# A change to a kernel

A Trainium2 kernel in Tile. Each change is traced through the code before it is run; then its result is given, and at the end why.

## The inputs

From the reference program:

~~~python
D_MODEL = 1024
BATCH = 1
SEQ = 256
DEPTH = 1
MEM_LEN = 256
HEAD_DIM = 64
MIX_WIDTH = D_MODEL
DA_WIDTH = MIX_WIDTH // 2
SB_WIDTH = MIX_WIDTH - DA_WIDTH
DA_HEADS = DA_WIDTH // (2 * HEAD_DIM)
DA_V = 2 * HEAD_DIM
SB_HEADS = SB_WIDTH // HEAD_DIM
DA_Q_COLS = DA_HEADS * 2 * HEAD_DIM
DA_K_COLS = DA_HEADS * 2 * HEAD_DIM
DA_V_COLS = DA_HEADS * DA_V
SB_COLS = SB_HEADS * HEAD_DIM
IN_COLS = DA_Q_COLS + DA_K_COLS + DA_V_COLS + 3 * SB_COLS
ROT_DIM = HEAD_DIM // 4
ROPE_THETA = 500000.0
X_HEADS = 4
X_HEAD_DIM = D_MODEL // X_HEADS
D_FF = 4 * D_MODEL
Q_BLOCK = 128
EPS = 1e-6
ROPE_THETA_2 = 10000.0
NORM_EPS = 1e-6
NEG = -1e30
NSA_HEADS = 12
NSA_KV_GROUPS = 3
NSA_HPG = NSA_HEADS // NSA_KV_GROUPS
CMP_BLOCK = 32
CMP_STRIDE = 16
CMP_HIDDEN = 256
SLC_BLOCK = 64
SLC_TOPK = 16
WIN_SIZE = 512
SLC_Q_BLOCK = 64
WIN_Q_BLOCK = 128
DIL_PAIRS = ((128, 1), (512, 4), (2048, 16))
DIL_GROUPS = len(DIL_PAIRS)
DIL_HPG = 4
DIL_HEADS = DIL_GROUPS * DIL_HPG
def setup_inputs(seed=0):
    out = dict(first_inputs(seed))
    for name, value in second_inputs(seed + 1).items():
        if name != "x":
            out[name + "_2"] = value
    return out
def setup_inputs(seed=0):
    import zlib
    import numpy as np
    out = dict(_drawn_inputs(seed))
    spreads = {}
    factors = {'lambda_k1': 3.127,
     'lambda_q2': 3.306,
     'g_subln': 4.834,
     'g_cross': 8.0,
     'g_mem': 8.0,
     'g_mlp': 3.211,
     'norm1_g_2': 7.557,
     'q_norm_a_2': 8.0,
     'k_norm_cmp_2': 8.0,
     'k_norm_slc_2': 8.0,
     'k_norm_win_2': 8.0,
     'cmp_k_pos_2': 5.913,
     'q_norm_b_2': 8.0,
     'k_norm_b_2': 8.0,
     'norm2_g_2': 8.825,
     'cmp_v_pos_2': 6.064}
    for name, (base, spread) in spreads.items():
        noise = np.random.default_rng([zlib.crc32(name.encode()), seed]).standard_normal(out[name].shape)
        drawn = base * np.exp(spread * noise) if base else spread * noise
        out[name] = __import__('jax').numpy.asarray(drawn.astype(out[name].dtype))
    for name, factor in factors.items():
        out[name] = (out[name] * factor).astype(out[name].dtype)
    return out
~~~

## The kernel

This version passes the check below. Parts that the changes do not touch are left out, as marked.

~~~python
import math
from contextlib import ExitStack
import numpy as np
import concourse.bass as bass
import concourse.tile as tile
from concourse import mybir
F32 = mybir.dt.float32
F32R = mybir.dt.float32r
I32 = mybir.dt.int32
AF = mybir.ActivationFunctionType
ALU = mybir.AluOpType
AX = mybir.AxisListType
PSUM = bass.MemoryType.PSUM
P = 128
T = 256
NT = 2
D = 1024
KC = 8
HD = 64
FF = 4096
EPS = 1e-6
BIG = 1e30
NCMP = 15
DA_H = 4
SB_H = 8
X_H = 4
NSA_H = 12
NSA_G = 3
DIL = ((128, 1), (512, 4), (2048, 16))
LAM_INIT = 0.8 - 0.6 * math.exp(-0.3 * 0)
MAIN_SET = "natural_log_exp_and_others"
GAINS = ("g_mix", "g_cross", "g_mem", "g_mlp", "g_final", "norm1_g_2", "norm2_g_2")
HEAD_GAINS = ("q_norm_a_2", "k_norm_slc_2", "k_norm_win_2", "q_norm_b_2", "k_norm_b_2", "k_norm_cmp_2")
WEIGHTS = ("w_in", "w_out", "w_xq", "w_xkv", "w_xo", "w_up", "w_down", "w_in_2", "cmp_k_w1_2", "cmp_k_w2_2",
           "cmp_v_w1_2", "cmp_v_w2_2", "w_o_a_2", "w_o_b_2", "w_out_2", "w_up_2", "w_down_2")
def shape_constants():
# ... lines 37 to 59 left out
    def cs(pos):
        ang = (pos.astype(np.float32)[:, None] * inv2[None, :]).astype(np.float32).astype(np.float64)
        return np.stack([np.cos(ang), np.sin(ang)], 1).astype(np.float32)
    c["rope2"] = np.ascontiguousarray(cs(np.arange(T)).reshape(NT, P, 2, half).transpose(1, 0, 2, 3))
    cc = np.minimum(cend, T - 1)
    c["ropec"] = np.tile(cs(cc), (NSA_G, 1, 1))
# ... lines 66 to 69 left out
def two_pi_pieces():
    rest, out = 2 * math.pi, []
    for _ in range(4):
        e = math.floor(math.log2(rest)) - 6
        p = math.floor(rest / 2.0 ** e) * 2.0 ** e
        out.append(p)
        rest -= p
    out.append(rest)
    return out
FILL_KEYS, FILL_SCORES, FILL_VALUES, FILL_DIL_SCORES, FILL_DIL_VALUES = 4, 1.5, 1, 2, 1
TRANSPOSE_DELAY = 2
LAST_PIECES = ((0, 1), (2, 3), (4, 5), (6,), (7,))
class Filler:
    def __init__(self, *gens):
        self.gens, self.debt = list(gens), 0.0
    def fill(self, work):
        self.debt += work
        while self.debt > 0 and self.gens:
            try:
                self.debt -= next(self.gens[0])
            except StopIteration:
                self.gens.pop(0)
        if not self.gens:
            self.debt = 0.0
    def flush(self):
        self.fill(1e9)
def run(gen):
    for _ in gen:
        pass
PAIR = (slice(0, 64), slice(64, 128))
class Builder:
    def __init__(self, ctx, tc, I, O):
        self.tc, self.nc, self.I, self.O = tc, tc.nc, I, O
        tp = lambda name, bufs, **kw: ctx.enter_context(tc.tile_pool(name=name, bufs=bufs, **kw))
        self.cp = tp("const", 1)
        self.sp = tp("main", 1)
        self.wp = tp("weights", 1)
        self.ps = tp("psum", 1, space=PSUM)
        self.n = 0
        self.dma = None
        self.z_read = []
        self.pt_made = None
    CLASSES = ((32, "c0", 28), (256, "c1", 7), (512, "c2", 7), (816, "c3", 7), (2048, "c8", 8))
    def both(self, i, earlier):
        for e in earlier:
            self.after(i, e, mybir.DependencyClass.Sync)
    def after(self, later, earlier, how=mybir.DependencyClass.NoSync):
        self.tc.add_manual_dep(later.ins, earlier.ins.name, mybir.DependencyInfo(
            how, mybir.DependencyReason.DATA), reason="table order")
    def with_tables(self, name, before, calls):
        nc = self.nc
        pre = nc.scalar.preload_act_table_set(name)
        self.after(pre, before)
        for call in calls:
            i = call()
            self.after(i, pre)
            pre = i
        self.after(nc.scalar.preload_act_table_set(MAIN_SET), pre)
    def t(self, shape, tag, bufs=None, dt=F32, pool=None):
        self.n += 1
        name = f"{tag}_{self.n}"
        if bufs is None:
            n = int(np.prod(shape[1:]))
            _, tag, bufs = next(c for c in self.CLASSES if c[0] >= n)
        return (pool or self.sp).tile(list(shape), dt, name=name, tag=tag, bufs=bufs)
    def G(self, shape=(P, 512)):
        return self.t(shape, "G", 3, pool=self.ps)
    def Z(self, shape=(P, 512)):
        return self.t(shape, "Z", 2, pool=self.ps)
    def X(self, shape=(P, 512)):
        return self.t(shape, "X", 2, pool=self.ps)
    def Oo(self, shape=(P, 512)):
        return self.t(shape, "O", 1, pool=self.ps)
    def const(self, name, shape, dt=F32, src=None, temp=None, eng=None):
        t = self.t(shape, temp, self.NP if temp == "p" else None) if temp else self.cp.tile(
            shape, dt, name="c_" + name)
        i = (eng or self.nc.sync).dma_start(t, self.I[name] if src is None else src)
        if self.dma is not None:
            self.after(i, self.dma)
        return t
    NRAW, NPART, NP = 6, 8, 10
    STEP = 16
    def wunit(self, src, j, n, dmas=1, before=None, hold_lo=None):
        nc = self.nc
        half = -(-j // 2) if n <= 268 or j == 2 else 2
        if j == 6:
            half = 4
        raws = []
        nh = -(-j // half)
        dmas = max(1, dmas // nh)
        for h in range(nh):
            k0, k1 = h * half, min(j, (h + 1) * half)
            raws.append(self.t([P, k1 - k0, n], "wraw", self.NRAW, pool=self.wp))
            for i in range(dmas):
                j0, j1 = k0 + i * (k1 - k0) // dmas, k0 + (i + 1) * (k1 - k0) // dmas
                if before:
                    before(h * dmas + i)
                self.dma = nc.sync.dma_start(raws[h][:, j0 - k0:j1 - k0], src[:, j0:j1])
        parts = {}
        rows, cols = (2, n) if n <= 268 else (1, n // max(1, n // 512))
        for j0 in range(0, j, rows):
            for c0 in range(0, n, cols):
                hi, lo = [self.t([P, 512 + self.STEP], tag, self.NPART, F32R, self.wp)[:, :rows * cols].rearrange(
                    "p (r c) -> p r c", r=rows) for tag in ("whi", "wlo")]
                h = j0 // half
                r = raws[h][:, j0 - h * half:j0 - h * half + rows, c0:c0 + cols]
                nc.scalar.activation(hi, r, AF.Copy)
                i = nc.vector.tensor_tensor(out=lo, in0=r, in1=hi, op=ALU.subtract)
                if hold_lo is not None:
                    self.after(i, hold_lo)
                parts[j0 // rows, c0 // cols] = hi, lo
        def get(k, c0=0, c1=n):
            b = c0 // cols
            return tuple(a[:, k % rows, c0 - b * cols:c1 - b * cols] for a in parts[k // rows, b])
        return get
    def wcols_ahead(self, w, c0):
        nc, n = self.nc, 256
        src = w[:, c0:c0 + n].rearrange("(k p) n -> p k n", p=P)
        raw = []
        for i in range(2):
            raw.append(self.t([P, 4, n], "wraw", self.NRAW, pool=self.wp))
            nc.sync.dma_start(raw[i], src[:, 4 * i:4 * i + 4])
        hi = self.t([P, KC, n], "wbh", dt=F32R)
        lo = self.t([P, KC, n], "wbl", dt=F32R)
        for j in range(0, KC, 2):
            self.split1(hi[:, j:j + 2], lo[:, j:j + 2], raw[j // 4][:, j % 4:j % 4 + 2])
        return lambda k, c0=0, c1=n: (hi[:, k, c0:c1], lo[:, k, c0:c1])
    def wcols(self, w, c0, n=256, dmas=1, before=None):
        return self.wunit(w[:, c0:c0 + n].rearrange("(k p) n -> p k n", p=P), KC, n, dmas, before)
    def wrows(self, w, r0, nr=2, hold_lo=None):
        return self.wunit(w[r0 * P:(r0 + nr) * P, :].rearrange("(k p) n -> p k n", p=P), nr, D, hold_lo=hold_lo)
    def mm3(self, out, w, x, first, last):
        mm = self.nc.tensor.matmul
        mm(out, w[0], x[0], start=first, stop=False, skip_group_check=True)
        mm(out, w[1], x[0], start=False, stop=False, skip_group_check=True)
        mm(out, w[0], x[1], start=False, stop=last, skip_group_check=True)
    def act(self, chunk, gain=None, nk=KC):
        nc = self.nc
        hi = self.t([P, nk, T], "acth", dt=F32R)
        lo = self.t([P, nk, T], "actl", dt=F32R)
        self.split(hi, lo, chunk, gain, range(nk))
        return hi, lo
    def split(self, hi, lo, chunk, gain, ks):
        for k in ks:
            self.split1(hi[:, k], lo[:, k], chunk(k), None if gain is None else gain[:, k:k + 1])
    def split1(self, hi, lo, c, g=None, scale=None):
        nc = self.nc
        if g is None and scale is None:
            nc.scalar.activation(hi, c, AF.Copy)
            return nc.vector.tensor_tensor(out=lo, in0=c, in1=hi, op=ALU.subtract)
        else:
            s = g if g is not None else scale
            nc.scalar.activation(hi, c, AF.Copy, scale=s)
            nc.vector.scalar_tensor_tensor(out=lo, in0=c, scalar=s, in1=hi, op0=ALU.mult, op1=ALU.subtract)
    def gemm_t(self, units, x, outs=None, nm=2, where=None, nk=KC):
        if outs is None:
            outs = []
        outs += [(where or self.G)((P, 2, T)) for _ in units]
        for k in range(nk):
            for u, o in zip(units, outs[-len(units):]):
                for m in range(nm):
                    self.mm3(o[:, m], u(k, m * P, m * P + P), (x[0][:, k], x[1][:, k]),
                             first=(k == 0 and m == 0), last=(k == nk - 1))
                yield 0.327 * nm
    def gemm_n(self, u, x, n, outs, where=None):
# ... lines 235 to 241 left out
        for k in range(KC):
# ... lines 243 to 249 left out
            yield 0.00256 * n
    def acc_new(self, other=False):
        banks = (self.G, self.G, self.G, self.Oo) if other else (self.Z, self.X, self.Z, self.X)
        return [b((P, 2, T)) for b in banks]
    def acc_add(self, acc, w, j, x, first, last, ms=range(KC), late=False):
        if late:
            mm = self.nc.tensor.matmul
            for m in ms:
                wj = w(j, m * P, m * P + P)
                mm(acc[m // 2][:, m % 2], wj[0], x[0], start=(first and m % 2 == 0), stop=False, skip_group_check=True)
                mm(acc[m // 2][:, m % 2], wj[1], x[0], start=False, stop=False, skip_group_check=True)
            for m in ms:
                wj = w(j, m * P, m * P + P)
                mm(acc[m // 2][:, m % 2], wj[0], x[1], start=False, stop=False, skip_group_check=True)
            return
        for m in ms:
            self.mm3(acc[m // 2][:, m % 2], w(j, m * P, m * P + P), x, first=(first and m % 2 == 0), last=last)
    def sumsq(self, x, gain2=None, square=None, whole=False):
        nc = self.nc
        acc = self.t([P, T], "ss")
# ... lines 270 to 288 left out
        return accs if gain2 is None else (accs, [acc2[:, 0], acc2[:, 1]])
    def rsqrt(self, out, in_, scale):
        nc = self.nc
        v = self.t(list(out.shape), "rsv")
        y = self.t(list(out.shape), "rsy")
        nc.vector.tensor_scalar(out=v, in0=in_, scalar1=scale, scalar2=EPS, op0=ALU.mult, op1=ALU.add)
        nc.scalar.activation(y, v, AF.Ln)
        nc.scalar.activation(y, y, AF.Exp, scale=-0.5)
        nc.vector.scalar_tensor_tensor(out=v, in0=v, scalar=-0.5, in1=y, op0=ALU.mult, op1=ALU.mult)
        nc.vector.tensor_tensor(out=v, in0=v, in1=y, op=ALU.mult)
        nc.vector.scalar_tensor_tensor(out=out, in0=v, scalar=1.5, in1=y, op0=ALU.add, op1=ALU.mult)
# ... lines 300 to 318 left out
    def row(self, r, tag, after=None):
        ps = self.Oo()
        d = self.t([P, NT, P], "diag")
        for tt in range(NT):
            self.nc.vector.tensor_scalar(out=d[:, tt], in0=self.ident, scalar1=r[:, tt:tt + 1], scalar2=None,
                                         op0=ALU.mult)
        i = self.nc.tensor.matmul(ps[:, :T], self.ones, d.rearrange("p t q -> p (t q)"), start=True, stop=True)
        if after is not None:
            self.after(i, after)
        out = self.t([P, T], tag)
        self.row_copy = self.nc.scalar.activation(out, ps[:, :T], AF.Copy)
        return out
    def rstd_t(self, acc, n, tag):
        ps = self.Oo()
        self.nc.tensor.matmul(ps[:, :T], self.ones, acc, start=True, stop=True)
        r = self.t([P, T], tag)
        self.rsqrt(r, ps[:, :T], 1.0 / n)
        return r
    def transpose(self, out, in_):
        n = in_.shape[0]
        self.mark = self.nc.tensor.transpose(out, in_, self.ident[:n, :n])
    def setup(self):
        nc, I = self.nc, self.I
        nc.scalar.preload_act_table_set(MAIN_SET)
        self.ones = self.cp.tile([P, P], F32, name="ones")
# ... lines 344 to 354 left out
        self.gsub = self.cp.tile([P, 1], F32, name="gsub")
        nc.vector.tensor_scalar(out=self.gsub, in0=gains[:, 56:57], scalar1=1.0 - LAM_INIT, scalar2=None,
                                op0=ALU.mult)
        self.one = self.cp.tile([P, 1], F32, name="one")
        nc.vector.memset(self.one, 1.0)
        self.zero = self.cp.tile([P, 1, 1], F32, name="zero")
        nc.vector.memset(self.zero, 0.0)
        self.nones = self.cp.tile([P, P], F32, name="nones")
        nc.gpsimd.memset(self.nones, -1.0)
    def setup2(self):
        self.tri = self.const("tri", [P, P])
        self.masks = self.const("masks", [P, 4, 256])
        self.lam()
    def rope1(self):
# ... lines 369 to 371 left out
        posf = self.cp.tile([P, NT], F32, name="posf")
        nc.vector.tensor_copy(posf, pos)
        ang = self.cp.tile([P, NT, 8], F32, name="ang")
        n = self.cp.tile([P, NT, 8], F32, name="angn")
# ... lines 376 to 384 left out
        self.sin1 = self.cp.tile([P, NT, 8], F32, name="sin1")
        self.cos1 = self.cp.tile([P, NT, 8], F32, name="cos1")
# ... lines 387 to 393 left out
    def lam(self):
        nc = self.nc
        v = self.const("lambdas", [P, 4, HD], src=self.I["lambdas"].to_broadcast([P, 4, HD]), temp="lv")
        p = self.t([P, 2, HD], "lamp")
        s = self.cp.tile([P, 2], F32, name="lams")
        self.lamb = self.cp.tile([P, 1], F32, name="lamb")
        nc.vector.tensor_tensor(out=p, in0=v[:, 0:4:2], in1=v[:, 1:4:2], op=ALU.mult)
        nc.vector.tensor_reduce(out=s, in_=p, axis=AX.X, op=ALU.add)
        nc.scalar.activation(s, s, AF.Exp)
        nc.vector.tensor_tensor(out=self.lamb, in0=s[:, 0:1], in1=s[:, 1:2], op=ALU.subtract)
        nc.vector.tensor_scalar(out=self.lamb, in0=self.lamb, scalar1=LAM_INIT, scalar2=None, op0=ALU.add)
# ... lines 405 to 410 left out
        rb = r[:, None, :].to_broadcast([P, 2, T])
# ... lines 412 to 461 left out
    def strict(self, x):
        return self.nc.gpsimd.affine_select(out=x, in_=x, pattern=[[1, P]], compare_op=ALU.is_gt, fill=0.0, base=0,
                                     channel_multiplier=-1)
# ... lines 465 to 492 left out
    def da_transposed(self, qk):
        qT, kT = [], []
        for h in range(DA_H):
            if h % 2 == 0:
                q2, k2 = self.t([P, 2, T], "qT"), self.t([P, 2, T], "kT")
            qT.append(q2[:, h % 2])
            kT.append(k2[:, h % 2])
            self.q_pair_t(qT[h], [qk[:, tt, 2 * h:2 * h + 2] for tt in range(NT)])
            self.k_pair_t(kT[h], [qk[:, tt, 8 + 2 * h:10 + 2 * h] for tt in range(NT)])
        return qT, kT
    def q_pair_t(self, out, ins, where=None):
        ps = (where or self.X)()
        for tt, x in enumerate(ins):
            self.transpose(ps[:, tt * P:(tt + 1) * P], x.rearrange("p a d -> p (a d)"))
        self.nc.scalar.activation(out, ps[:, :T], AF.Copy, scale=-0.125)
    def k_pair_t(self, out, ins, where=None):
        ps = (where or self.X)()
        for tt, x in enumerate(ins):
            self.transpose(ps[:, (1 - tt) * P:(2 - tt) * P], x.rearrange("p a d -> p (a d)"))
        self.nc.scalar.activation(out, ps[:, :T], AF.Copy)
    def scores2(self, q, k):
        mm = self.nc.tensor.matmul
        zs = [self.Z(), self.Z()]
        for rs, z in zip(PAIR, zs):
            i = mm(z[:, 0:256], q[rs, P:T], k[rs, 0:256], start=True, stop=True)
            self.both(i, self.z_read)
        for rs, z in zip(PAIR, zs):
            mm(z[:, 256:384], q[rs, 0:P], k[rs, 128:256], start=True, stop=True)
        return zs
    def pv2(self, po, v0, v1, pts, first, last, made=None):
        mm = self.nc.tensor.matmul
        for a, rs in enumerate(PAIR):
            i = mm(po[rs, P:T], v1[a], pts[a][:, 256:384], start=first, stop=False, skip_group_check=True)
            self.both(i, [made or self.pt_made])
        for a, rs in enumerate(PAIR):
            mm(po[rs], v0[a], pts[a][:, 0:256], start=False, stop=last, skip_group_check=True)
    QS = (slice(0, 256), slice(256, 384))
    def masked_min(self, s, z1, z0, mask, m):
        for i, (z, mk) in enumerate(((z1, mask), (z0, mask[:, 0:P]))):
            r = self.nc.vector.tensor_tensor_reduce(out=s[:, self.QS[i]], in0=z, in1=mk, scale=1.0, scalar=3e38,
                                                    op0=ALU.add, op1=ALU.min, accum_out=m[:, i:i + 1])
        self.z_read = [r]
    def exps(self, s, m, sums):
        for i, sl in enumerate(self.QS):
            self.nc.scalar.activation(s[:, sl], s[:, sl], AF.Exp, scale=-1.0, bias=m[:, i:i + 1],
                                      accum_out=sums[:, i:i + 1])
    def scale_rows(self, p, f):
        a, b = self.QS
        self.nc.vector.tensor_scalar(out=p[:, a], in0=p[:, a], scalar1=f[:, 0:1], scalar2=None, op0=ALU.mult)
        self.nc.scalar.activation(p[:, b], p[:, b], AF.Copy, scale=f[:, 1:2])
    def probs_t(self, p):
        ps = self.X()
        self.transpose(ps[:, 0:P], p[:, 256:384])
        self.transpose(ps[:, P:T], p[:, P:T])
        self.transpose(ps[:, T:T + P], p[:, 0:P])
        pt = self.t([P, 384], "pt", 4)
        self.pt_made = self.nc.scalar.activation(pt, ps[:, :384], AF.Copy)
        return pt
    def pv(self, po, v0, v1, pt, first, last):
        mm = self.nc.tensor.matmul
        mm(po[:, P:T], v1, pt[:, 256:384], start=first, stop=False, skip_group_check=True)
        mm(po, v0, pt[:, 0:256], start=False, stop=last, skip_group_check=True)
# ... lines 555 to 576 left out
        po = self.Oo((P, T))
# ... lines 578 to 599 left out
    def rr(self, ss, tag):
        got = []
        def get():
            if not got:
                r = self.rstd_n([ss], D, tag + "n")
                got.extend((self.row(r, tag), r))
            return got
        return get
    def mem_act(self):
# ... lines 609 to 624 left out
        return (hi, lo), [ss]
    def out_rows(self, wsrc, order, x, first, acc=None, evac=None, hold_lo=None, fin=((0, 1), (2, 3), (4, 5), (6, 7))):
        acc = acc or self.acc_new()
        for i, u in enumerate(order):
# ... lines 629 to 640 left out
    def block1(self):
        nc, I = self.nc, self.I
# ... lines 643 to 647 left out
        yc = lambda k: (y[0][:, k], y[1][:, k])
# ... lines 649 to 651 left out
        F = Filler(self.sb_project(act, 1, rr, sb[1]))
# ... lines 653 to 656 left out
        F = Filler(self.da_project(act, rr()[1], da))
# ... lines 658 to 662 left out
        F = Filler(self.mem_project(mact, self.rr(mss, "mrb"), mk, mv))
# ... lines 664 to 678 left out
        def evac(sl, o):
            nc.vector.tensor_tensor(out=h1[:, sl], in0=o, in1=x[:, sl], op=ALU.add)
# ... lines 681 to 683 left out
        nc, I = self.nc, self.I
# ... lines 685 to 692 left out
        def q_out(u):
            nc.vector.scalar_tensor_tensor(out=q[:, 2 * u:2 * u + 2], in0=outs[u], scalar=-1.0 / 16,
                                           in1=rr()[0][:, None, :].to_broadcast([P, 2, T]), op0=ALU.mult, op1=ALU.mult)
# ... lines 696 to 712 left out
        def evac(sl, a):
            nc.vector.tensor_tensor(out=h2[:, sl], in0=a, in1=h[:, sl], op=ALU.add)
# ... lines 715 to 741 left out
        po = self.Oo((P, 2, T))
# ... lines 743 to 752 left out
        def relu2(u, o):
            s = self.t([P, 2, T], "ma")
            t = self.t([P, 2, T], "mt")
            nc.scalar.activation(t, o, AF.Relu)
            nc.vector.scalar_tensor_tensor(out=s, in0=o, scalar=0.0, in1=t, op0=ALU.max, op1=ALU.mult)
            if u % 2 == 0:
                a["tile"] = self.t([P, 2, 2, 2, T], "mhl", dt=F32R)
            hi, lo = a["tile"][:, u % 2, 0], a["tile"][:, u % 2, 1]
            self.split1(hi, lo, s)
            for j in range(2):
                a[2 * u + j] = hi[:, j], lo[:, j]
# ... lines 764 to 768 left out
        acc = None
# ... lines 770 to 781 left out
    def mlp_residual(self, h, out):
        nc = self.nc
        def finish(sl, acc, r2):
            n = sl.stop - sl.start
            t = self.t([P, n, T], "mt", 2)
            nc.vector.tensor_tensor(out=t, in0=acc, in1=r2[:, None, :].to_broadcast([P, n, T]), op=ALU.mult)
            nc.vector.tensor_tensor(out=out[:, sl], in0=t, in1=h[:, sl], op=ALU.add)
        return finish
    def before_block2(self, u):
        if u == 4:
            self.setup_block2()
        w = self.I["w_in_2"]
        if u == 11:
            self.ahead = [self.wcols_ahead(w, 768)]
        if u == 13:
            self.ahead.append(self.wcols_ahead(w, 0))
    def setup_block2(self):
# ... lines 799 to 803 left out
        self.headsel = self.const("headsel", [64, 4])
# ... lines 805 to 809 left out
        for i in range(5):
            r = cp.tile([P, NT, 2, HD], F32, name=f"rt{i}")
# ... lines 812 to 814 left out
        self.rtc = cp.tile([48, 2, HD], F32, name="rtc")
        self.rope_table(self.rtc, hg[0:48, 5], self.ropec)
        self.gg = cp.tile([P, 8], F32, name="gg")
        nc.vector.tensor_tensor(out=self.gg, in0=self.g["g_final"], in1=self.g["norm1_g_2"], op=ALU.mult)
    def rope_table(self, out, g, cs):
        nc, n = self.nc, out.shape[0]
        two = lambda ap: ap.rearrange("p (a b) -> p a b", a=2)
        nc.vector.tensor_tensor(out=two(out[:, 0]), in0=two(g), in1=cs[:, 0, None, :].to_broadcast([n, 2, 32]),
                                op=ALU.mult)
        nc.vector.scalar_tensor_tensor(out=out[:, 1, 0:32], in0=g[:, 32:64], scalar=-1.0, in1=cs[:, 1], op0=ALU.mult,
                                       op1=ALU.mult)
        nc.vector.tensor_tensor(out=out[:, 1, 32:64], in0=g[:, 0:32], in1=cs[:, 1], op=ALU.mult)
# ... lines 827 to 835 left out
        v2 = (lambda ap: ap) if len(dims) == 3 else (lambda ap: ap.rearrange("p (a h) -> p a h", a=dims[1]))
# ... lines 837 to 855 left out
    def blocks(self, kc2, v0, pos):
        nc = self.nc
        bk = self.t([P, 16, 3, 16], "bk")
        nc.gpsimd.memset(bk[:, :, :, NCMP:], 0.0)
        for g in range(3):
            src = kc2[:, v0 + g]
            lo = src[:, 0:240].rearrange("p (c j two) -> p j c two", j=8, two=2)[:, :, :, 0]
            hi = src[:, 16:256].rearrange("p (c j two) -> p j c two", j=8, two=2)[:, :, :, 0]
            for j0, x in ((0, lo), (8, hi)):
                nc.vector.tensor_tensor(out=bk[:, j0:j0 + 8, g, 0:NCMP], in0=x,
                                        in1=pos[:, j0:j0 + 8, None].to_broadcast([P, 8, NCMP]), op=ALU.add)
        return bk.rearrange("p j g c -> p j (g c)")
    def compress(self, b2, w1, res):
        nc = self.nc
        o = self.G()
        for half in range(2):
            w = self.t([P, 8, 256], "cw")
            nc.sync.dma_start(w, w1[half * 1024:(half + 1) * 1024, :].rearrange("(k p) n -> p k n", p=P))
            for k in range(8):
                kk = 8 * half + k
                rs = slice(64 * (k % 2), 64 * (k % 2) + 48)
                nc.tensor.matmul(o[rs, 0:256], b2[:, kk], w[:, k], start=(kk < 2), stop=(kk > 13),
                                 skip_group_check=True)
                yield 0.43
        t = self.t([48, 256], "cmpt")
        x = self.t([48, 256], "cmpx")
        nc.scalar.activation(t, o[64:112, 0:256], AF.Copy)
        nc.vector.tensor_tensor(out=x, in0=o[0:48, 0:256], in1=t, op=ALU.add)
        nc.scalar.activation(t, x, AF.Square)
# ... lines 885 to 892 left out
        g = self.t([P, 2, 48], "cmpg")
        nc.scalar.activation(e, ps[:, 0:96], AF.Exp, scale=-2.0 * math.sqrt(2.0 / math.pi))
        nc.vector.tensor_scalar(out=e, in0=e, scalar1=1.0, scalar2=None, op0=ALU.add)
        nc.vector.reciprocal(out=e, in_=e)
        nc.vector.tensor_tensor(out=g.rearrange("p m c -> p (m c)"), in0=ps[:, 96:192], in1=e, op=ALU.mult)
        res.append(g)
    def nsa_project(self, act, rr, res, q0):
        nc, w = self.nc, self.I["w_in_2"]
        kc2 = self.t([P, 6, T], "kc2")
        o = []
        yield from self.gemm_t([self.ahead[0]], act, o, where=self.Z)
        yield from self.gemm_t([self.wcols(w, 1024, 128)], act, o, 1, self.Z)
        rb, rrn = rr()
        outs = [o[0][:, 0], o[0][:, 1], o[1][:, 0]]
        for i, o in enumerate(outs):
            t = self.t([P, T], "kcs")
            nc.vector.tensor_tensor(out=t, in0=o, in1=rb, op=ALU.mult)
            for a in range(2):
                rs = slice(64 * a, 64 * a + 64)
                nc.scalar.activation(kc2[0:64, 2 * i + a], t[rs], AF.Copy)
                nc.scalar.activation(kc2[64:128, 2 * i + a, 0:255], t[rs, 1:256], AF.Copy)
        nc.gpsimd.memset(kc2[64:128, :, 255:256], 0.0)
        yield from self.nsa_queries(act, rrn, 0, q0, self.ahead[1])
        bs = [self.blocks(kc2, 0, self.pos_k), self.blocks(kc2, 3, self.pos_v)]
        kv = self.t([P, NT, 804], "kv")
        res += [bs, kv]
        for u, n in enumerate((256, 256, 292)):
            o = []
            yield from self.gemm_n(self.wcols(w, 1152 + 256 * u, n), act, n, o, self.X if u == 2 else None)
            for tt in range(NT):
                nc.scalar.activation(kv[:, tt, 256 * u:256 * u + n], o[tt], AF.Copy, scale=rrn[:, tt:tt + 1])
    def nsa_keys(self, kv):
        nc = self.nc
        gate = self.t([P, 3, NSA_H, 2], "gate")
        e = self.t([P, NT, 36], "gatee")
        nc.scalar.activation(e, kv[:, :, 768:804], AF.Exp, scale=-1.0)
        nc.vector.tensor_scalar(out=e, in0=e, scalar1=1.0, scalar2=None, op0=ALU.add)
        for tt in range(NT):
            nc.vector.reciprocal(out=gate[:, :, :, 1 - tt], in_=e[:, tt].rearrange("p (h b) -> p b h", b=3))
        kn = [self.t([P, 6, 2, HD], "kn") for _ in range(NT)]
        xs = [kv[:, tt, 0:768].rearrange("p (a b) -> p a b", b=384)[:, :, 0:192].rearrange("p a (h d) -> p a h d", d=HD)
              for tt in range(NT)]
        self.norm_rope_k(xs, kn)
        kts = self.t([P, 3, 256], "kts")
        ktw = self.t([P, 3, 256], "ktw")
        def transposed():
            for g in range(3):
                for dst, h in ((kts, g), (ktw, 3 + g)):
                    self.k_pair_t(dst[:, g, 0:256], [kn[tt][:, h] for tt in range(NT)])
            return kts, ktw, gate
        return transposed
    def cmp_keys(self, hk, hv):
        nc, mm = self.nc, self.nc.tensor.matmul
        o = self.Oo()
        for m in range(2):
            mm(o[0:48, 0:HD], hk[:, m], self.w2k[:, m], start=(m == 0), stop=(m == 1))
        kc = self.t([48, 1, HD], "kcn")
        nc.scalar.activation(kc[:, 0], o[0:48, 0:HD], AF.Copy)
        kcn = self.t([48, 1, 2, HD], "kcd")
        self.norm_rope([kc], lambda tt, i: self.rtc[:, i], [kcn[:, :, 0]], 1)
        nc.vector.tensor_copy(kcn[:, :, 1], kcn[:, :, 0])
        ps = self.X()
        self.transpose(ps[:, 0:48], kcn.rearrange("p a b d -> p (a b d)"))
        kct = self.t([P, NSA_G, 2, 16], "kct")
        nc.gpsimd.memset(kct, 0.0)
        for a in range(2):
            rs = slice(64 * a, 64 * a + 64)
            nc.scalar.activation(kct[rs, :, a], ps[rs, 0:48].rearrange("p (g c) -> p g c", c=16), AF.Copy)
        rep = self.t([P, 2, 3, 4, 16], "hvrep")
        for m in range(2):
            nc.vector.tensor_copy(rep[:, m], hv[:, m].rearrange("p (g c) -> p g c", c=16)[:, :, None, :].to_broadcast(
                [P, 3, 4, 16]))
        o = self.Oo()
        for g in range(3):
            for m in range(2):
                mm(o[0:64, g * HD:(g + 1) * HD], rep[:, m, g].rearrange("p r c -> p (r c)"), self.w2v[:, m],
                   start=(m == 0), stop=(m == 1))
        vx = self.t([P, 3, 4, HD], "vx")
        nc.gpsimd.memset(vx[64:128], 0.0)
        ov = o[0:64, 0:192].rearrange("p (g d) -> p g d", d=HD)
        for h in range(4):
            nc.scalar.activation(vx[0:64, :, h], ov, AF.Copy, scale=self.headsel[:, h:h + 1])
        return kct, vx
    def norm_rope_k(self, xs, kn):
        nc = self.nc
        sq = self.t([P, NT, 6 * HD], "nsq")
        ss = self.t([P, NT, 6], "nss")
        rs = self.t([P, NT, 6], "nrs")
        for tt, x in enumerate(xs):
            nc.scalar.activation(sq[:, tt].rearrange("p (a h d) -> p a h d", a=2, d=HD), x, AF.Square)
        nc.vector.tensor_reduce(out=ss, in_=sq.rearrange("p t (h d) -> p t h d", d=HD), axis=AX.X, op=ALU.add)
        self.rsqrt(rs, ss, 1.0 / HD)
        for tt, x in enumerate(xs):
            xn = sq[:, tt].rearrange("p (a h d) -> p a h d", a=2, d=HD)
            nc.vector.tensor_tensor(out=xn, in0=x, in1=rs[:, tt].rearrange("p (a h) -> p a h", a=2)[
                :, :, :, None].to_broadcast([P, 2, 3, HD]), op=ALU.mult)
            b = self.t([P, 6, HD], "nrb", 2)
            for j in range(2):
                tab = self.rt[1 + j][:, tt]
                hs = slice(3 * j, 3 * j + 3)
                for i in range(2):
                    o, f = slice(32 * i, 32 * i + 32), slice(32 - 32 * i, 64 - 32 * i)
                    nc.gpsimd.tensor_tensor(out=b[:, hs, o], in0=xn[:, j, :, f],
                                            in1=tab[:, 1, None, o].to_broadcast([P, 3, 32]), op=ALU.mult)
                nc.vector.tensor_tensor(out=xn[:, j], in0=xn[:, j], in1=tab[:, 0, None, :].to_broadcast([P, 3, HD]),
                                        op=ALU.mult)
            x6 = sq[:, tt].rearrange("p (h d) -> p h d", d=HD)
            for i in range(2):
                nc.vector.tensor_tensor(out=kn[tt][:, :, i], in0=x6, in1=b, op=ALU.add)
    def nsa_queries(self, act, rrn, g, res, w=None):
        nc = self.nc
        q = self.t([P, NT, 4, HD], "qn")
        o = []
        yield from self.gemm_n(w or self.wcols(self.I["w_in_2"], 256 * g), act, 256, o)
        for tt in range(NT):
            nc.scalar.activation(q[:, tt], o[tt], AF.Copy, scale=rrn[:, tt:tt + 1])
        qs = [q[:, tt] for tt in range(NT)]
        self.norm_rope(qs, lambda tt, i: self.rt[0][:, tt, i], qs, 4)
        qt = self.t([P, 2, T], "qt")
        res += [qt, q]
    def nsa_queries_t(self, qt, q):
        for c in range(2):
            self.q_pair_t(qt[:, c], [q[:, tt, 2 * c:2 * c + 2] for tt in range(NT)])
    def nsa_cmp(self, g, qt, kct, gate):
        nc, R = self.nc, 4
        cz = self.t([P, R, 2, 16], "cz")
        z = self.Z((P, 2, 2, 2, 16))
        for c in range(2):
            for i in range(2):
                nc.tensor.matmul(z[:, c, i], qt[:, c, (1 - i) * P:(2 - i) * P], kct[:, g], start=(c == 0 and i == 0),
                                 stop=True, skip_group_check=True)
        for c in range(2):
# ... lines 1025 to 1031 left out
        nc.vector.tensor_tensor(out=cz3, in0=cz3, in1=mb, op=ALU.subtract)
        nc.scalar.activation(cz, cz, AF.Exp, scale=-1.0)
        sc = self.t([P, R, 2], "mx")
        nc.vector.tensor_reduce(out=sc, in_=cz, axis=AX.X, op=ALU.add)
# ... lines 1036 to 1043 left out
    def nsa_cmp_t(self, pc):
        pct = self.t([P, T], "pct")
        self.nc.gpsimd.memset(pct[64:128], 0.0)
        ps = self.X()
        for i in range(2):
            self.transpose(ps[0:64, (1 - i) * P:(2 - i) * P], pc[:, i].rearrange("p r c -> p (r c)"))
        self.nc.scalar.activation(pct[0:64], ps[0:64, :T], AF.Copy)
        return pct
    def nsa_scores(self, g, c, qt, kts, ktw, gate, F, work):
        nc = self.nc
        sums = self.t([P, 2, 2, 2], "sum")
        ps_ = {}
        for b, kt in enumerate((kts, ktw)):
            for a, z in enumerate(self.scores2(qt[:, c], kt[:, g])):
                s = self.t([P, 384], "p", self.NP)
                m = self.t([P, 2], "mx")
                self.masked_min(s, z[:, 0:256], z[:, 256:384], self.masks[:, 0], m)
                self.exps(s, m, sums[:, b, a])
                ps_[a, b] = s
            F.fill(2 * work)
        f = self.t([P, 2, 2, 2], "rec")
        nc.vector.reciprocal(out=f, in_=sums)
        h = 4 * g + 2 * c
        nc.vector.tensor_tensor(out=f, in0=f, in1=gate[:, 1:3, h:h + 2], op=ALU.mult)
        return ps_, f
    def nsa_values(self, g, c, ps_, f, kv, vx, pct, y, F, work):
        po = self.Oo((P, T))
        for b in range(2):
            for a in range(2):
                self.scale_rows(ps_[a, b], f[:, b, a])
            pts = [self.probs_t(ps_[a, b]) for a in range(2)]
            if b == 0:
                self.nc.tensor.matmul(po, vx[:, g, 2 * c:2 * c + 2].rearrange("p a d -> p (a d)"), pct, start=True,
                                      stop=False, skip_group_check=True)
            F.fill(2 * work)
            vs = slice(192 + 384 * b + HD * g, 192 + 384 * b + HD * g + HD)
            self.pv2(po, [kv[:, 0, vs]] * 2, [kv[:, 1, vs]] * 2, pts, False, b == 1)
        self.split1(*y, po)
    def dil_project(self, act, rrn, res):
        nc, w = self.nc, self.I["w_dil"]
        nat, late = [], []
        def transposed(n, i):
            xt = self.t([P, 3, T], "dxt")
            for g in range(3):
                (self.q_pair_t, self.k_pair_t)[i](xt[:, g], [nat[n][:, tt, 2 * g:2 * g + 2] for tt in range(NT)])
                yield 0.4
            nat[n] = xt
        for u in range(9):
            o = []
            while 384 * len(nat) < 256 * (u + 1):
                nat.append(self.t([P, NT, 6, HD], "dn"))
            yield from self.gemm_n(self.wcols(w, 256 * u), act, 256, o)
            c = 256 * u
            while c < 256 * (u + 1):
                e = min(256 * (u + 1), (c // 384 + 1) * 384)
                x = nat[c // 384].rearrange("p t h d -> p t (h d)")
                for tt in range(NT):
                    nc.scalar.activation(x[:, tt, c % 384:c % 384 + e - c], o[tt][:, c - 256 * u:e - 256 * u], AF.Copy,
                                         scale=rrn[:, tt:tt + 1])
                i, pair = c // 384 % 3, c // 1152
                if e % 384 == 0 and i < 2:
                    xs = [nat[c // 384][:, tt] for tt in range(NT)]
                    self.norm_rope(xs, lambda tt, j: self.rt[3 + i][:, tt, j], xs, 6)
                    late.append((u + TRANSPOSE_DELAY, transposed(c // 384, i)))
                c = e
            while late and late[0][0] <= u:
                yield from late.pop(0)[1]
            if u >= 4 and 0 not in res and len(late) <= (u > 4):
                res[0] = nat[0:3]
        for _, g in late:
            yield from g
        res[1] = nat[3:6]
    def dil_scores(self, qt, kt, F, work, between=None):
        nc = self.nc
        ms = [self.t([P, 3, 2], "mx") for _ in range(2)]
        ss = [[], []]
        for g in range(3):
            if between:
                between(g)
            for a, z in enumerate(self.scores2(qt[:, g], kt[:, g])):
                s = self.t([P, 384], "p", self.NP)
                self.masked_min(s, z[:, 0:256], z[:, 256:384], self.masks[:, 1 + g], ms[a][:, g])
                ss[a].append(s)
            F.fill(2 * work)
        fs = []
        for a in range(2):
            m = self.t([P, 2], "mx")
            nc.vector.tensor_reduce(out=m, in_=ms[a].rearrange("p g i -> p i g"), axis=AX.X, op=ALU.min)
            sums = self.t([P, 3, 2], "sum")
            for g in range(3):
                self.exps(ss[a][g], m, sums[:, g])
            f = self.t([P, 2], "rec")
            nc.vector.tensor_reduce(out=f, in_=sums.rearrange("p g i -> p i g"), axis=AX.X, op=ALU.add)
            nc.vector.reciprocal(out=f, in_=f)
            fs.append(f)
        return ss, fs
    def dil_values(self, po, ss, fs, v, F, work):
        nc = self.nc
        ds = [self.t([P, NT, P], "diag") for _ in range(2)]
        for d, f in zip(ds, fs):
            for tt in range(NT):
                made = nc.gpsimd.tensor_scalar(out=d[:, tt], in0=self.ident, scalar1=f[:, 1 - tt:2 - tt],
                                               scalar2=None, op0=ALU.mult)
        for g in range(3):
            pts = [self.probs_t(ss[a][g]) for a in range(2)]
            F.fill(2 * work)
            vs = [v[:, :, 2 * g + a] for a in range(2)]
            self.pv2(po[:, 0], [x[:, 0] for x in vs], [x[:, 1] for x in vs], pts, g == 0, g == 2)
            if g < 2:
                yield
        for rs, d in zip(PAIR, ds):
            i = nc.tensor.matmul(po[rs, 1], self.ones[:, 0:64], d.rearrange("p t q -> p (t q)"), start=True, stop=True,
                                 skip_group_check=True)
            self.both(i, [made])
    def gate_project(self, act, rb, base, gates):
        nc = self.nc
        g = self.t([P, KC, T], "gm")
        gates.append(g)
        for u in range(4):
            o = []
            yield from self.gemm_t([self.wcols(self.I["w_in_2"], base + 256 * u)], act, o)
            s = g[:, 2 * u:2 * u + 2]
            nc.vector.tensor_tensor(out=s, in0=o[0], in1=rb[:, None, :].to_broadcast([P, 2, T]), op=ALU.mult)
            nc.scalar.activation(s, s, AF.Exp, scale=-1.0)
            nc.gpsimd.tensor_scalar(out=s, in0=s, scalar1=2.0 ** 63, scalar2=None, op0=ALU.min)
            nc.scalar.activation(s, s, AF.Ln, bias=self.one)
            nc.scalar.activation(s, s, AF.Exp, scale=-1.0)
    def first_mixer_out(self, y, gates):
        nc = self.nc
        for u in range(4):
            o = []
            w = self.wunit(self.I["w_o_a_2"][:, 256 * u:256 * u + 256].rearrange("(k p) n -> p k n", p=P), 6, 256)
            yield from self.gemm_t([w], y, o, nk=6)
            g = gates[0][:, 2 * u:2 * u + 2]
            nc.vector.tensor_tensor(out=g, in0=g, in1=o[0], op=ALU.mult)
    def block2(self, h):
        nc, I = self.nc, self.I
        hc = lambda k: h[:, k]
        act = self.act(hc, self.gg)
        ss, ss2 = self.sumsq(h, self.g["g_final"])
        rf, rrn = self.rstd_n([ss, ss2], D, "rrn")
        rb = self.row(rrn, "rb")
        rr = lambda: (rb, rrn)
        res = []
        qs = [[], [], []]
        run(self.nsa_project(act, rr, res, qs[0]))
        bs, kv = res
        hk, hv = [], []
        keys = self.nsa_keys(kv)
        F = Filler(self.nsa_queries(act, rrn, 1, qs[1]), self.compress(bs[0], I["cmp_k_w1_2"], hk),
                   self.nsa_queries(act, rrn, 2, qs[2]), self.compress(bs[1], I["cmp_v_w1_2"], hv))
        F.fill(FILL_KEYS)
        kts, ktw, gate = keys()
        F.fill(FILL_KEYS)
        self.nsa_queries_t(*qs[0])
        F.fill(1)
        y = (self.t([P, KC, T], "acth", dt=F32R), self.t([P, KC, T], "actl", dt=F32R))
        yc = lambda k: (y[0][:, k], y[1][:, k])
        dil, gates = {}, []
        sc, pct = {}, {}
        sc[0, 0] = self.nsa_scores(0, 0, qs[0][0], kts, ktw, gate, F, FILL_SCORES)
        sc[0, 1] = self.nsa_scores(0, 1, qs[0][0], kts, ktw, gate, F, FILL_SCORES)
        F.flush()
        F = Filler(self.gate_project(act, rb, 4260, gates), self.dil_project(act, rrn, dil),
                   self.gate_project(act, rb, 5284, gates))
        kct, vx = self.cmp_keys(hk[0], hv[0])
        F.fill(2)
        pc = self.nsa_cmp(0, qs[0][0], kct, gate)
        for g in range(NSA_G):
            if g + 1 < NSA_G:
                self.nsa_queries_t(*qs[g + 1])
            F.fill(1)
            pct = self.nsa_cmp_t(pc)
            for c in range(2):
                self.nsa_values(g, c, *sc.pop((g, c)), kv, vx, pct, yc(2 * g + c), F, FILL_VALUES)
                if g + 1 < NSA_G:
                    sc[g + 1, c] = self.nsa_scores(g + 1, c, qs[g + 1][0], kts, ktw, gate, F, FILL_SCORES)
                    if c == 0:
                        pc = self.nsa_cmp(g + 1, qs[g + 1][0], kct, gate)
                elif c == 0:
                    while 0 not in dil:
                        F.fill(1.0)
                    sc[0] = self.dil_scores(*dil[0][:2], F, FILL_DIL_SCORES)
        F.gens.append(self.first_mixer_out(y, gates))
        for pair in range(2):
            po = self.Oo((P, 2, T))
            values = self.dil_values(po, *sc.pop(pair), dil[pair][2], F, FILL_DIL_VALUES)
            if pair == 0:
                while 1 not in dil:
                    F.fill(1.0)
                sc[1] = self.dil_scores(*dil[1][:2], F, FILL_DIL_SCORES, lambda g: next(values, None))
            run(values)
            t = self.t([P, T], "dy")
            nc.scalar.activation(t, po[:, 1], AF.Copy)
            nc.vector.tensor_tensor(out=t, in0=po[:, 0], in1=t, op=ALU.mult)
            self.split1(*yc(6 + pair), t)
        F.flush()
        mx = (self.t([P, KC, T], "acth", dt=F32R), self.t([P, KC, T], "actl", dt=F32R))
        pins = []
        def evac_b(mp, o):
            sl = slice(2 * mp, 2 * mp + 2)
            g = gates[1][:, sl]
            a = nc.vector.tensor_tensor(out=g, in0=g, in1=o, op=ALU.mult)
            b = nc.vector.tensor_tensor(out=g, in0=g, in1=gates[0][:, sl], op=ALU.add)
            pins.append((a, b, self.split1(mx[0][:, sl], mx[1][:, sl], g)))
        acc = self.acc_new(True)
        w = self.wrows(I["w_o_b_2"], 0)
        for mp in range(4):
            for j in range(2):
                self.acc_add(acc, w, j, yc(6 + j), j == 0, j == 1, (2 * mp, 2 * mp + 1))
            evac_b(mp, acc[mp])
        order = [pins[i][j] for i, j in ((0, 0), (0, 1), (1, 0), (1, 1), (0, 2), (2, 0), (2, 1), (1, 2),
                                             (3, 0), (3, 1), (2, 2), (3, 2))]
        for x, y in zip(order, order[1:]):
            self.after(y, x)
        rf = self.row(rf, "rf", self.mark)
        for k in range(KC):
            i = nc.vector.scalar_tensor_tensor(out=h[:, k], in0=h[:, k], scalar=self.g["g_final"][:, k:k + 1],
                                               in1=rf, op0=ALU.mult, op1=ALU.mult)
            self.after(i, pins[3][2])
        x3 = self.t([P, KC, T], "h")
        def evac(sl, o):
            nc.vector.tensor_tensor(out=x3[:, sl], in0=o, in1=h[:, sl], op=ALU.add)
        self.out_rows(I["w_out_2"], range(4), lambda k: (mx[0][:, k], mx[1][:, k]), True, evac=evac, hold_lo=pins[0][2])
        return x3
    def out_residual(self, h, out):
        nc = self.nc
        def finish(sl, acc, r2):
            n = sl.stop - sl.start
            t = self.t([P, n, T], "mt")
            nc.vector.tensor_tensor(out=t, in0=acc, in1=r2[:, None, :].to_broadcast([P, n, T]), op=ALU.mult)
            nc.vector.tensor_tensor(out=t, in0=t, in1=h[:, sl], op=ALU.add)
            nc.sync.dma_start(out.rearrange("(k p) t -> p k t", p=P)[:, sl], t)
        return finish
def build(tc, I, O):
    with ExitStack() as ctx:
        b = Builder(ctx, tc, I, O)
        b.setup()
        h2 = b.block1()
        h3 = b.t([P, KC, T], "h")
        b.mlp(h2, b.g["g_mlp"], I["w_up"], I["w_down"], b.mlp_residual(h2, h3), b.before_block2)
        x3 = b.block2(h3)
        b.mlp(x3, b.g["norm2_g_2"], I["w_up_2"], I["w_down_2"], b.out_residual(x3, O["out"]))
def layout(inputs):
    a = {n: np.asarray(inputs[n]) for n in inputs}
    f = lambda x: np.ascontiguousarray(x)
    out = {n: f(a[n][0]) for n in WEIGHTS}
    out["w_dil"] = f(a["w_in_2"][0][:, 1956:4260].reshape(D, 3, 3, 2, P).transpose(0, 3, 1, 2, 4).reshape(D, 2304))
# ... lines 1292 to 1301 left out
def kernel(**inputs):
    import concourse.bacc as bacc
    from concourse.bass_utils import run_bass_kernel_spmd
    nc = bacc.Bacc("TRN2", target_bir_lowering=False, num_devices=1)
    arrays = layout(inputs)
    ins = {n: nc.dram_tensor(n, a.shape, mybir.dt.from_np(a.dtype), kind="ExternalInput").ap()
           for n, a in arrays.items()}
    out = nc.dram_tensor("out", (D, T), F32, kind="ExternalOutput").ap()
    with tile.TileContext(nc, schedule_with_timeline_sim=True) as tc:
        build(tc, ins, {"out": out})
    r = run_bass_kernel_spmd(nc, [arrays], core_ids=[0])
    return np.ascontiguousarray(r.results[0]["out"].T)[None]
~~~

## The check

Each version is built for the chip and then run in the instruction-level simulator with its race detector on. The run must end, and the outputs must be finite and agree with the reference within bounds. A version can fail by a data race, a semaphore race, a deadlock, NaN or inf, wrong values, a read of memory that it has not written, or a refusal by the build. The simulator fills memory that was never written with NaN and refuses most reads of bytes that still belong to an earlier tile. Tile gives a tile its slot at its first write; tiles of one tag take their slots in the order in which the code first writes them, while other ready work may be reordered; a deadlock over slots is found when the kernel is built.

## Change 1, to the kernel above

~~~diff
--- before.py
+++ after.py
@@ -933,8 +933,8 @@
         xs = [kv[:, tt, 0:768].rearrange("p (a b) -> p a b", b=384)[:, :, 0:192].rearrange("p a (h d) -> p a h d", d=HD)
               for tt in range(NT)]
         self.norm_rope_k(xs, kn)
-        kts = self.t([P, 3, 256], "kts")
-        ktw = self.t([P, 3, 256], "ktw")
+        self.kt2 = self.t([P, 2048], "kt2")
+        kts, ktw = [self.kt2[:, 768 * i:768 * i + 768].rearrange("p (g k) -> p g k", k=256) for i in range(2)]
         def transposed():
             for g in range(3):
                 for dst, h in ((kts, g), (ktw, 3 + g)):
@@ -967,12 +967,15 @@
             for m in range(2):
                 mm(o[0:64, g * HD:(g + 1) * HD], rep[:, m, g].rearrange("p r c -> p (r c)"), self.w2v[:, m],
                    start=(m == 0), stop=(m == 1))
-        vx = self.t([P, 3, 4, HD], "vx")
-        nc.gpsimd.memset(vx[64:128], 0.0)
+        v01 = self.kt2[:, 1536:2048].rearrange("p (g h d) -> p g h d", g=2, d=HD)
+        v2 = self.t([P, 4, HD], "vx")
+        nc.gpsimd.memset(v01[64:128], 0.0)
+        nc.gpsimd.memset(v2[64:128], 0.0)
         ov = o[0:64, 0:192].rearrange("p (g d) -> p g d", d=HD)
         for h in range(4):
-            nc.scalar.activation(vx[0:64, :, h], ov, AF.Copy, scale=self.headsel[:, h:h + 1])
-        return kct, vx
+            nc.scalar.activation(v01[0:64, :, h], ov[:, 0:2], AF.Copy, scale=self.headsel[:, h:h + 1])
+            nc.scalar.activation(v2[0:64, h], ov[:, 2], AF.Copy, scale=self.headsel[:, h:h + 1])
+        return kct, [v01[:, 0], v01[:, 1], v2]
     def norm_rope_k(self, xs, kn):
         nc = self.nc
         sq = self.t([P, NT, 6 * HD], "nsq")
@@ -1073,7 +1076,7 @@
                 self.scale_rows(ps_[a, b], f[:, b, a])
             pts = [self.probs_t(ps_[a, b]) for a in range(2)]
             if b == 0:
-                self.nc.tensor.matmul(po, vx[:, g, 2 * c:2 * c + 2].rearrange("p a d -> p (a d)"), pct, start=True,
+                self.nc.tensor.matmul(po, vx[g][:, 2 * c:2 * c + 2].rearrange("p a d -> p (a d)"), pct, start=True,
                                       stop=False, skip_group_check=True)
             F.fill(2 * work)
             vs = slice(192 + 384 * b + HD * g, 192 + 384 * b + HD * g + HD)
@@ -1168,9 +1171,9 @@
             nc.gpsimd.tensor_scalar(out=s, in0=s, scalar1=2.0 ** 63, scalar2=None, op0=ALU.min)
             nc.scalar.activation(s, s, AF.Ln, bias=self.one)
             nc.scalar.activation(s, s, AF.Exp, scale=-1.0)
-    def first_mixer_out(self, y, gates):
-        nc = self.nc
-        for u in range(4):
+    def first_mixer_out(self, y, gates, us):
+        nc = self.nc
+        for u in us:
             o = []
             w = self.wunit(self.I["w_o_a_2"][:, 256 * u:256 * u + 256].rearrange("(k p) n -> p k n", p=P), 6, 256)
             yield from self.gemm_t([w], y, o, nk=6)
@@ -1197,14 +1200,14 @@
         F.fill(FILL_KEYS)
         self.nsa_queries_t(*qs[0])
         F.fill(1)
-        y = (self.t([P, KC, T], "acth", dt=F32R), self.t([P, KC, T], "actl", dt=F32R))
-        yc = lambda k: (y[0][:, k], y[1][:, k])
         dil, gates = {}, []
         sc, pct = {}, {}
         sc[0, 0] = self.nsa_scores(0, 0, qs[0][0], kts, ktw, gate, F, FILL_SCORES)
         sc[0, 1] = self.nsa_scores(0, 1, qs[0][0], kts, ktw, gate, F, FILL_SCORES)
         F.flush()
-        F = Filler(self.gate_project(act, rb, 4260, gates), self.dil_project(act, rrn, dil),
+        y = (self.t([P, KC, T], "acth", dt=F32R), self.t([P, KC, T], "actl", dt=F32R))
+        yc = lambda k: (y[0][:, k], y[1][:, k])
+        F = Filler(self.dil_project(act, rrn, dil), self.gate_project(act, rb, 4260, gates),
                    self.gate_project(act, rb, 5284, gates))
         kct, vx = self.cmp_keys(hk[0], hv[0])
         F.fill(2)
@@ -1224,7 +1227,7 @@
                     while 0 not in dil:
                         F.fill(1.0)
                     sc[0] = self.dil_scores(*dil[0][:2], F, FILL_DIL_SCORES)
-        F.gens.append(self.first_mixer_out(y, gates))
+        F.gens.append(self.first_mixer_out(y, gates, range(3)))
         for pair in range(2):
             po = self.Oo((P, 2, T))
             values = self.dil_values(po, *sc.pop(pair), dil[pair][2], F, FILL_DIL_VALUES)
@@ -1239,7 +1242,7 @@
             self.split1(*yc(6 + pair), t)
         F.flush()
         mx = (self.t([P, KC, T], "acth", dt=F32R), self.t([P, KC, T], "actl", dt=F32R))
-        pins = []
+        pins, y_a = [], y
         def evac_b(mp, o):
             sl = slice(2 * mp, 2 * mp + 2)
             g = gates[1][:, sl]
@@ -1248,10 +1251,12 @@
             pins.append((a, b, self.split1(mx[0][:, sl], mx[1][:, sl], g)))
         acc = self.acc_new(True)
         w = self.wrows(I["w_o_b_2"], 0)
+        self.acc_add(acc, w, 0, yc(6), True, False)
         for mp in range(4):
-            for j in range(2):
-                self.acc_add(acc, w, j, yc(6 + j), j == 0, j == 1, (2 * mp, 2 * mp + 1))
+            self.acc_add(acc, w, 1, yc(7), False, True, (2 * mp, 2 * mp + 1))
             evac_b(mp, acc[mp])
+            if mp == 1:
+                run(self.first_mixer_out(y_a, gates, (3,)))
         order = [pins[i][j] for i, j in ((0, 0), (0, 1), (1, 0), (1, 1), (0, 2), (2, 0), (2, 1), (1, 2),
                                              (3, 0), (3, 1), (2, 2), (3, 2))]
         for x, y in zip(order, order[1:]):
~~~

### Trace

1. Hunks, in order.
 - nsa_keys: kts and ktw (768 floats each, class c3) become views of one `[P, 2048]` tile kt2 in c8.
 - cmp_keys: vx (768, c3) splits. Groups 0 and 1 go into kt2[:, 1536:2048], and group 2 goes into a 256-float c1 tile.
 - nsa_values: `vx[g]` now indexes a list.
 - first_mixer_out: takes a list of units.
 - block2: y is created after the flush, and dil_project runs before the first gate_project.
 - Unit 3 leaves the filler. `y_a` keeps y.
 - The w_o_b_2 accumulation runs row 0 over all four banks, then row 1 per bank, with unit 3 run after bank 1. It touches tags G, O, whi, wlo, wraw.

2. Shapes and views. kts is columns 0:768 and ktw 768:1536, each rearranged to 3 x 256. v01 is 512 = 2 x 4 x 64. `v01[0:64, :, h]` is [64, 2, 64], matched by `ov[:, 0:2]`. `v2[0:64, h]` is [64, 64], matched by `ov[:, 2]`. The consumer takes `vx[g][:, 2 * c:2 * c + 2]`, giving [128, 2, 64], contiguous, so 128 columns as before. For g = 2, v2 has the same [P, 4, 64] shape.

3. Are all bytes written before being read? k_pair_t writes 256 columns on 128 partitions for each of g = 0, 1, 2, into both kts and ktw. Partitions 64 to 127 of v01 and v2 come from the two memsets, and 0 to 63 from h = 0..3. `self.kt2` is set in nsa_keys, called well before cmp_keys. The memsets go to SBUF, which GpSimd may write; the PSUM reads of ov stay on ScalarE and so off GpSimd, which by the Trainium skill's PSUM page cannot access PSUM. Closed by those writers.

4. Does c8, with 8 slots, still suffice?
 - At the start of nsa_project: h, four ahead tiles, act hi and lo, kc2 = 8, unchanged.
 - After both ahead units and `blocks`: h, act 2, kv = 4. kt2 makes 5, leaving three slots for the cw tiles.
 - After the flush: h, act 2, kv, kt2, y 2 = 7. The first gm makes 8.
 - The second gm is a ninth, so it needs a release. kt2 is last read by nsa_scores(2, 1) and, for groups 0 and 1, by nsa_values(1, 1). kv is last read by nsa_values(2, 1).

5. Can the second gm wait on something that waits on it? Its first write is the multiply in gate_project(5284), which holds a G bank. nsa_scores, nsa_cmp and nsa_values use Z, X and O, plus tags p and pt. No c8 tile is first written between the second gm and those last reads; the next is mx, after `F.flush()`. The fill budget also places it late: dil_project is about 9 x 8 x 0.655 = 47, against roughly 53 to the end of the NSA loop, and the first gate is about 21 more. The wait has no cycle.

6. Does c3, with 7 slots, hold the earlier dil_project? kts, ktw and vx no longer occupy it. dn tiles appear at u = 0, 1, 3, 4, 6, 7. dxt tiles appear after u = 3, 4, 7 and at the end. At u = 7 the set is dxt0, dxt1, dn2, dn3, dn4, dn5 and the new dxt: 7. The final dxt follows the release of dn3: again 7. This matters because a dil transpose holds an X bank that nsa_values also needs. The norm_rope scratch is left out; at u = 7 it comes before dn5's first write, with five tiles live, so up to two would fit.

7. Does c1, with 7 slots, hold v2? Long-lived: rb, gate, kct, v2. At nsa_cmp(1): pct(0), cz and the probability tile come on top, 7 in all. Part of nsa_cmp and norm_rope is left out, so any extra c1 scratch there cannot be counted. A wait there would look to pct(0), freed by nsa_values(0, 1), whose own printed tiles are not c1. No printed line closes a cycle; a thin margin remains.

8. Filler order. gates is appended 4260 first, then 5284, so gates[0] and gates[1] keep their meaning. `while 0 not in dil` and `while 1 not in dil` advance the generator now at the head. first_mixer_out is appended after all six NSA chunks of y are emitted, behind both gate projections, and `F.flush()` completes units 0 to 2. y is first written in nsa_values(0, 0), after its new place, and `yc` is defined before that use.

9. The accumulation. For j = 0, m = 0..7, `start` is true only for even m, the first matmul in each bank. By the Trainium skill's PSUM page this clears the bank's bits, so odd m overwrites its clear half. j = 1 has first False and adds to both halves. Each acc tile is 2 x 256 fp32 = 2 KiB, one bank, so starts in other banks disturb nothing.

10. Unit 3 in the middle: does its G tile deadlock? acc[0..2] hold all three G slots. The run stands after evac_b(0) and evac_b(1), so the fourth G tile takes acc[0]'s slot once `a` of mp = 0 has read it; that needs only the earlier matmuls. acc[3] in O waits for pair 1's po, read before dy is split.
 - whi and wlo: w holds 4 parts, unit 3 takes 3: 7 of 8. Unit 2's parts are released by earlier matmuls.
 - wraw: 2 + 2 of 6, at most 1024 floats each.

11. Do the pins force a cycle? The chain runs 0a, 0b, 1a, 1b, 0s, 2a, 2b, 1s, 3a, 3b, 2s, 3s. Unit 3's multiply and its weight subtractions are not pinned. They feed only 3b through gates[0][:, 6:8], and need only 0a through G. out_rows holds its lo parts for 0s, which does not need unit 3. No edge returns.

12. Values and names. Unit 3 multiplies gates[0][:, 6:8] before evac_b(3) reads it in program order; evac_b(0..2) read units 0 to 2. `y_a` and the call are used before `for x, y in zip(...)` rebinds y. `F.gens.append` also evaluates y as the pair. At x3, c8 holds h, y 2, gm 2, mx 2 and x3 = 8 at most.

13. Forecast. No fault follows from the printed lines. The riskiest access is unit 3's G tile amid a live accumulation, closed by evac_b(0) preceding it and by the one-way pin chain. Next is the ninth c8 tile, closed by kt2's last reads not depending on gates. The remaining doubt is a slot deadlock in c1 or c3 through unseen scratch. A pass is expected.

Verdict before the run: it passes the check (chance of passing: 80 in 100).

### Result

The version passed the check. It also gave the right result on a Trainium2 chip.

## Why change 1 passed

A near version deadlocked:

~~~text
DeadlockException: Deadlock detected!
Tile X_1433_7726 (needed by I-7727, InstMatmult from kernel.py::339) is waiting for a slot of tag 'X' of pool 'psum' (bufs=2); all of that tag's slots are held by X_1430_7716, X_1431_7720.
Tile p_1479_7916 (needed by I-7917, InstCustomDveAnt from kernel.py::532) is waiting for a slot of tag 'p' of pool 'main' (bufs=10); all of that tag's slots are held by p_1340_7306, p_1342_7312, p_1358_7373, p_1360_7379, p_1399_7574, p_1401_7580, p_1417_7640, p_1419_7646, p_1459_7843, p_1460_7846.
[cut]
~~~

From that version to this one:

~~~diff
--- before.py
+++ after.py
@@ -934,6 +934,6 @@
               for tt in range(NT)]
         self.norm_rope_k(xs, kn)
-        kt2 = self.t([P, 2, 3, 256], "kt2")
-        kts, ktw = kt2[:, 0], kt2[:, 1]
+        self.kt2 = self.t([P, 2048], "kt2")
+        kts, ktw = [self.kt2[:, 768 * i:768 * i + 768].rearrange("p (g k) -> p g k", k=256) for i in range(2)]
         def transposed():
             for g in range(3):
@@ -968,10 +968,13 @@
                 mm(o[0:64, g * HD:(g + 1) * HD], rep[:, m, g].rearrange("p r c -> p (r c)"), self.w2v[:, m],
                    start=(m == 0), stop=(m == 1))
-        vx = self.t([P, 3, 4, HD], "vx")
-        nc.gpsimd.memset(vx[64:128], 0.0)
+        v01 = self.kt2[:, 1536:2048].rearrange("p (g h d) -> p g h d", g=2, d=HD)
+        v2 = self.t([P, 4, HD], "vx")
+        nc.gpsimd.memset(v01[64:128], 0.0)
+        nc.gpsimd.memset(v2[64:128], 0.0)
         ov = o[0:64, 0:192].rearrange("p (g d) -> p g d", d=HD)
         for h in range(4):
-            nc.scalar.activation(vx[0:64, :, h], ov, AF.Copy, scale=self.headsel[:, h:h + 1])
-        return kct, vx
+            nc.scalar.activation(v01[0:64, :, h], ov[:, 0:2], AF.Copy, scale=self.headsel[:, h:h + 1])
+            nc.scalar.activation(v2[0:64, h], ov[:, 2], AF.Copy, scale=self.headsel[:, h:h + 1])
+        return kct, [v01[:, 0], v01[:, 1], v2]
     def norm_rope_k(self, xs, kn):
         nc = self.nc
@@ -1074,5 +1077,5 @@
             pts = [self.probs_t(ps_[a, b]) for a in range(2)]
             if b == 0:
-                self.nc.tensor.matmul(po, vx[:, g, 2 * c:2 * c + 2].rearrange("p a d -> p (a d)"), pct, start=True,
+                self.nc.tensor.matmul(po, vx[g][:, 2 * c:2 * c + 2].rearrange("p a d -> p (a d)"), pct, start=True,
                                       stop=False, skip_group_check=True)
             F.fill(2 * work)
~~~

The tight place is class c3, `(816, "c3", 7)`, while `dil_project` runs inside the NSA loop. After unit u = 7 the live tiles are two `dxt` and four `dn`, which makes 6; the third `dxt` is the seventh. It fits only because `vx` is gone: `v01 = self.kt2[:, 1536:2048]` takes groups 0 and 1, and `v2 = self.t([P, 4, HD], "vx")` is a 256-float c1 tile.

The near version kept `vx = self.t([P, 3, 4, HD], "vx")`, 768 floats in c3, live until `nsa_values` of the last group. That makes eight. `dxt` takes its slot at its first copy, so its transposes already hold X banks; likely these are X_1430_7716 and X_1431_7720. The waiting X_1433 fits the bank of `nsa_cmp_t` for the last group, which comes before `probs_t`. Neither then gets an X bank, so the p tiles are not consumed and `vx` is never released. Ten p slots fill and p_1479_7916 waits. The message names X and p; the c3 link is cut off and follows from the count.

The rule comes from the code: slots per class against live tiles. kt2 itself costs no extra c8 slot over the near version, since 1536 and 2048 floats both fall in c8.

The trace in hindsight. The forecast was right. Step 6 decided it: it counted 7 of 7 and tied the spare slot to the removed `vx` and to the X bank that `nsa_values` needs.

Step 5 is false twice. "dil_project is about 9 x 8 x 0.655 = 47" leaves out four `dxt` at 3 x 0.4, so about 52. "roughly 53 to the end of the NSA loop" should be 2 + 3 x 21 = 65. The second gate begins at about 73, so its conclusion survives.

Step 6 on `norm_rope` scratch and step 7 on the probability tile rested on left-out lines; the built version settles that neither causes a slot deadlock.

To carry over. When generators run ahead inside a loop that holds a long-lived tile, count that tile's slot class at the generator's fullest point, and check whether the tile waiting there keeps a PSUM bank which the long-lived tile's last reader needs.
